# A change to a kernel

A Trainium2 kernel in Tile. Each change is traced through the code before it is run; then its result is given, and at the end why.

## The inputs

From the reference program:

~~~python
D_MODEL = 2048
BATCH = 1
SEQ = 1024
DEPTH = 1
D_MIX = D_MODEL
POOL_WIDTH = D_MIX // 2
SSM_WIDTH = D_MIX - POOL_WIDTH
POOL_WINDOWS = (2, 4, 8, 16)
N_POOL_GROUPS = len(POOL_WINDOWS)
POOL_GROUP = POOL_WIDTH // N_POOL_GROUPS
SSM_GROUP = 16
N_SSM_GROUPS = SSM_WIDTH // SSM_GROUP
SSM_STATE = 64
PLE_DIM = 256
EPS = 1e-6
DT_MIN = 1e-3
DT_MAX = 1e-1
A_RE_MAX = -1e-4
kernel_name = "hybrid_pool_s5_parallel_heads"
_drawn_inputs = setup_inputs
def setup_inputs(seed: int = 0) -> dict:
    key = jax.random.key(seed)
    ks = jax.random.split(key, 20)
    f32 = jnp.float32
    n = lambda k, shape, s: jax.random.normal(k, shape, f32) * s
    x = jax.random.normal(ks[0], (BATCH, SEQ, D_MODEL), f32)
    p = jax.random.normal(ks[1], (DEPTH, BATCH, SEQ, PLE_DIM), f32)
    norm_gain = 1.0 + n(ks[2], (DEPTH, D_MODEL), 0.02)
    w_in = n(ks[3], (DEPTH, D_MODEL, 2 * D_MIX), D_MODEL ** -0.5)
    w_pool = n(ks[4], (DEPTH, N_POOL_GROUPS, POOL_GROUP, POOL_GROUP), POOL_GROUP ** -0.5)
    pool_scale = 1.0 + n(ks[5], (DEPTH, POOL_WIDTH), 0.02)
    a_re = -0.5 + n(ks[6], (DEPTH, N_SSM_GROUPS, SSM_STATE), 0.01)
    a_im = (math.pi * jnp.arange(SSM_STATE, dtype=f32))[None, None, :] + n(
        ks[7], (DEPTH, N_SSM_GROUPS, SSM_STATE), 0.01)
    log_dt = jax.random.uniform(ks[8], (DEPTH, N_SSM_GROUPS), f32,
                                math.log(DT_MIN), math.log(DT_MAX))
    b_scale = (2.0 * SSM_GROUP) ** -0.5
    b_re = n(ks[9], (DEPTH, N_SSM_GROUPS, SSM_STATE, SSM_GROUP), b_scale)
    b_im = n(ks[10], (DEPTH, N_SSM_GROUPS, SSM_STATE, SSM_GROUP), b_scale)
    c_scale = SSM_STATE ** -0.5
    c_re = n(ks[11], (DEPTH, N_SSM_GROUPS, SSM_GROUP, SSM_STATE), c_scale)
    c_im = n(ks[12], (DEPTH, N_SSM_GROUPS, SSM_GROUP, SSM_STATE), c_scale)
    d_skip = n(ks[13], (DEPTH, SSM_WIDTH), 1.0)
    w_glu = n(ks[14], (DEPTH, SSM_WIDTH, 2 * SSM_WIDTH), SSM_WIDTH ** -0.5)
    w_out = n(ks[15], (DEPTH, D_MIX, D_MODEL), D_MIX ** -0.5)
    w_ple = n(ks[16], (DEPTH, PLE_DIM, D_MODEL), PLE_DIM ** -0.5)
    w_ple_gate = n(ks[17], (DEPTH, D_MODEL, D_MODEL), D_MODEL ** -0.5)
    final_gain = 1.0 + n(ks[18], (D_MODEL,), 0.02)
    return {"x": x, "p": p, "norm_gain": norm_gain, "w_in": w_in, "w_pool": w_pool,
            "pool_scale": pool_scale, "a_re": a_re, "a_im": a_im, "log_dt": log_dt,
            "b_re": b_re, "b_im": b_im, "c_re": c_re, "c_im": c_im, "d_skip": d_skip,
            "w_glu": w_glu, "w_out": w_out, "w_ple": w_ple, "w_ple_gate": w_ple_gate,
            "final_gain": final_gain}
def setup_inputs(seed=0):
    import zlib
    import numpy as np
    out = dict(_drawn_inputs(seed))
    spreads = {}
    factors = {'norm_gain': 5.666,
     'pool_scale': 22.026,
     'a_re': 64.0,
     'a_im': 41.92,
     'log_dt': 42.184,
     'b_re': 58.896,
     'b_im': 58.88,
     'c_re': 59.28,
     'c_im': 58.264,
     'final_gain': 8.054,
     'p': 7.946,
     'w_ple': 7.938,
     'w_ple_gate': 8.0}
    for name, (base, spread) in spreads.items():
        noise = np.random.default_rng([zlib.crc32(name.encode()), seed]).standard_normal(out[name].shape)
        drawn = base * np.exp(spread * noise) if base else spread * noise
        out[name] = __import__('jax').numpy.asarray(drawn.astype(out[name].dtype))
    for name, factor in factors.items():
        out[name] = (out[name] * factor).astype(out[name].dtype)
    return out
~~~

## The kernel

This version passes the check below. Parts that the changes do not touch are left out, as marked.

~~~python
from contextlib import ExitStack
import concourse.bass as bass
import concourse.tile as tile
from concourse import mybir
from concourse._compat import with_exitstack
from concourse.masks import make_identity
F32 = mybir.dt.float32
F32R = mybir.dt.float32r
I32 = mybir.dt.int32
AF = mybir.ActivationFunctionType
ALU = mybir.AluOpType
PSUM = bass.MemoryType.PSUM
DRAM = bass.MemoryType.DRAM
P = 128
L = 1024
HT = 512
D = 2048
KD = D // P
W = 1024
# ... lines 20 to 22 left out
C = 16
T = 8
# ... lines 25 to 34 left out
def hybrid_trunk(ctx: ExitStack, tc: tile.TileContext, x, p, norm_gain, w_in, w_pool, pool_scale,
# ... lines 36 to 38 left out
    sp = nc.sync
# ... lines 40 to 48 left out
    w_glu = w_glu[0].rearrange("(k p) c -> p k c", p=P)
    w_out = w_out[0].rearrange("(k p) c -> p k c", p=P)
    w_ple = w_ple[0].rearrange("(k p) c -> p k c", p=P)
    w_ple_gate = w_ple_gate[0].rearrange("(k p) c -> p k c", p=P)
    cst = ctx.enter_context(tc.tile_pool(name="cst", bufs=1))
    s_p = ctx.enter_context(tc.tile_pool(name="s_p", bufs=32))
    q_p = ctx.enter_context(tc.tile_pool(name="q_p", bufs=2))
    r_p = ctx.enter_context(tc.tile_pool(name="r_p", bufs=3))
    w_p = ctx.enter_context(tc.tile_pool(name="w_p", bufs=NW))
    st_p = ctx.enter_context(tc.tile_pool(name="st_p", bufs=11))
    mm_p = ctx.enter_context(tc.tile_pool(name="mm_p", bufs=4, space=PSUM))
    aux_p = ctx.enter_context(tc.tile_pool(name="aux_p", bufs=4, space=PSUM))
    dr = ctx.enter_context(tc.tile_pool(name="dr", bufs=1, space=DRAM))
    ctx.enter_context(tc.manual_schedule())
    xT_d = dr.tile([D, L], F32, name="xT_d")
    u_d = dr.tile([W, T, NC], F32, name="u_d")
    g_d = dr.tile([W, T, NC], F32, name="g_d")
    sg_d = dr.tile([W, L], F32, name="sg_d")
# ... lines 67 to 73 stand in the diff
    K_d = dr.tile([G * C * P + P], F32, name="K_d")
    def st(dt=F32, shape=(P, HT), name="st"):
        return st_p.tile(list(shape), dt, tag="st", name=name)
    def slot(name):
        return s_p.tile([P, 2, HT], F32R, tag="S", name=name)
    def aux(name="aux"):
        return aux_p.tile([P, HT], F32, tag="aux", name=name)
    def f(ap):
        return ap.bitcast(F32)
    def tt(eng, o, a, b, op):
        eng.tensor_tensor(out=o, in0=a, in1=b, op=op)
    def ts(eng, o, a, s1, op0, s2=None, op1=None):
        if op1 is None:
            eng.tensor_scalar(out=o, in0=a, scalar1=s1, scalar2=None, op0=op0)
        else:
            eng.tensor_scalar(out=o, in0=a, scalar1=s1, scalar2=s2, op0=op0, op1=op1)
    def stt(o, a, s, b, op0, op1):
        dve.scalar_tensor_tensor(out=o, in0=a, scalar=s, in1=b, op0=op0, op1=op1)
    ident = cst.tile([P, P], F32, name="ident")
# ... lines 93 to 95 left out
    inv = cst.tile([P, 16], F32, name="inv")
# ... lines 97 to 105 left out
    AR = cst.tile([P, 64], F32, name="AR")
# ... lines 107 to 112 left out
    same = cst.tile([64, C], F32, name="same")
# ... lines 114 to 120 left out
    ssq = cst.tile([P, 2, 4, 9], F32, name="ssq")
    rs4 = cst.tile([P, 2, 4], F32, name="rs4")
    chunks = []
    steps = []
    def chunk(ap, nk):
        chunks.append({"ap": ap, "nk": nk, "raw": None, "last": None})
        return len(chunks) - 1
    def step(ch, kk, mats, pre=(), post=()):
# ... lines 129 to 131 left out
    def wide_step(ch, mats, post=()):
        if ch is not None:
            chunks[ch]["last"] = len(steps)
        steps.append({"ch": ch, "kk": None, "mats": mats, "pre": [], "post": list(post),
                      "w": None, "nw": 0 if ch is None else 2, "dur": 0.64 * len(mats)})
    acts = {}
    banks = {}
    bg = []
    clock = [0.0, 0.0]
    late = []
    def store(o, i, n=1):
        late.append([n, o, i])
# ... lines 144 to 151 left out
        ch["raw"] = r_p.tile([P, 4, P], F32, tag="raw", name="raw")
# ... lines 153 to 155 left out
        sp.dma_start(out=o, in_=ch["ap"])
# ... lines 157 to 172 left out
        raw = chunks[sd["ch"]]["raw"][:, sd["kk"]:sd["kk"] + 2]
        w = w_p.tile([P, 2, 2, P], F32R, tag="w", name="w")
        act.copy(out=w[:, 0], in_=raw)
        tt(dve, w[:, 1], raw, f(w[:, 0]), ALU.subtract)
        sd["w"] = w
    def split_wide(raw):
        hi, lo = (w_p.tile([P, 2, 2, P], F32R, tag="w", name="w").rearrange(
            "p a b c -> p (a b c)") for _ in range(2))
        act.copy(out=hi, in_=raw)
        tt(dve, lo, raw, f(hi), ALU.subtract)
        return hi, lo
# ... lines 184 to 209 left out
        for key, ks, start, stop in sd["mats"]:
            if start:
                banks[key] = mm_p.tile([P, HT], F32, tag="mm", name="mm")
# ... lines 213 to 252 left out
    def block(wap, ks, halves, akey, bkey, post):
        n = len(ks)
        for c0 in range(0, n, 4):
            nk = min(4, n - c0)
            ch = chunk(wap[:, c0:c0 + nk], nk)
            for kk in range(0, nk, 2):
                k = c0 + kk
                mats = [((bkey, h), [(akey(ks[k + i]), h) for i in range(2)], k == 0, k + 2 == n)
                        for h in halves]
                last = k + 2 == n
                step(ch, kk, mats, post=[(lambda h=h: post(h)) for h in halves] if last else ())
# ... lines 264 to 278 stand in the diff
            if c2 == c1 + 256:
                sp.dma_start(out=u["raw"][:, kh].rearrange("p k n c -> p k (n c)"),
                             in_=w[:, k0:k0 + 4, c1:c1 + 512])
            else:
                for n, c in enumerate((c1, c2)):
# ... lines 284 to 290 stand in the diff
                tt(dve, u["t3"], quad(1, 1), quad(0, 1), ALU.subtract)
            elif i == 3:
                tt(dve, quad(0, 1), quad(0, 1), quad(0, 0), ALU.subtract)
            elif i == 4:
                tt(dve, quad(0, 0), quad(0, 0), u["t3"], ALU.add)
            elif i == 8:
                tt(dve, quad(1, 0), quad(1, 0), quad(0, 0), ALU.subtract)
        wq = {"11": lambda: quad(0, 0), "12": lambda: quad(1, 0), "s2": lambda: quad(0, 0),
              "s3": lambda: u["t3"], "s1": lambda: quad(0, 1), "s4": lambda: quad(1, 1),
# ... lines 300 to 302 left out
        s0 = len(steps)
        for i, prod in enumerate(PRODS):
            for b in range(2):
                def src(prod=prod, b=b, i=2 * i + b):
# ... lines 307 to 313 left out
    def pair(src, i, h):
        return src[i * P:(i + 1) * P, h * HT:(h + 1) * HT]
    def sums_load(j, src, kp, pr_):
        q = [s_p.tile([P, 2, HT], F32, tag="S", name="cq") for _ in range(2)]
        cmt["q", j, kp] = q
        for h in range(2):
            for i in range(2):
                sp.dma_start(out=q[h][:, i], in_=pair(src, pr_[i], h))
    def sums_make(j, kp):
        q = cmt.pop(("q", j, kp))
        a11, a12, a21, a22 = q[0][:, 0], q[0][:, 1], q[1][:, 0], q[1][:, 1]
        s1 = st(name="cs")
# ... lines 326 to 331 left out
    def comb_load(j, src, prod, kp, pr_):
        sl = cmt[j, prod, kp] = slot("cb")
        if prod[0] == "s":
            i = cm_d[j, int(prod[1]) - 1, kp * P:(kp + 1) * P]
        else:
            i = pair(src, pr_[int(prod[1]) - 1], int(prod[0]) - 1)
        sp.dma_start(out=f(sl[:, 1]), in_=i)
    def comb_split(slab, j, prod, kp):
        sl = cmt.pop((j, prod, kp))
        acts[slab, prod, kp] = sl
        act.copy(out=sl[:, 0], in_=f(sl[:, 1]))
# ... lines 343 to 354 left out
            t = s_p.tile([P, 4, 256], F32, tag="S", name="xs")
# ... lines 356 to 397 left out
        dg = st(name="dg")
# ... lines 399 to 403 left out
        dg = xq.pop(("dg", h))
# ... lines 405 to 407 left out
        act.copy(out=rstd[:, h * HT:(h + 1) * HT], in_=b)
# ... lines 409 to 411 left out
        def post(h):
            o = st(name="u")
            b = banks.pop((("u", mb), h))
            tt(dve, o.rearrange("p (t k) -> p k t", t=T), b.rearrange("p (k t) -> p k t", t=T),
               rs(h).rearrange("p (k t) -> p k t", t=T), ALU.mult)
            store(u_d[mb * P:(mb + 1) * P, :, h * 64:(h + 1) * 64],
                  o.rearrange("p (t k) -> p t k", t=T))
        return post
    held = []
    def gate_post(nm, mb, dst):
        def post(h):
            b = banks.pop(((nm, mb), h))
            tt(dve, b, b, rs(h), ALU.mult)
            s = st(name="gs")
            act.activation(out=s, in_=b, func=AF.Sigmoid)
            held.append((s, b))
            if h:
                for i in range(2):
                    s, b = held.pop(0)
                    tt(dve, s, s, b, ALU.mult)
                    store(dst[mb * P:(mb + 1) * P, i * HT:(i + 1) * HT], s, 2)
# ... lines 433 to 448 left out
    first = {}
    for h in range(2):
        for c0 in range(0, KD, 4):
# ... lines 452 to 465 left out
    for (h, j), at in first.items():
        at = max(1, at - X1)
# ... lines 468 to 473 left out
        at = first[h, 7] - 4
# ... lines 475 to 477 left out
    for mb in range(NH):
        steps[max(first[1, 0], first[0, 7] - X1 + 8) + mb]["pre"].append(lambda mb=mb: u_scale(mb))
    for mb in range(NH, KW):
        block(in_cols(16 + mb), ALLK, (0, 1), hn_key, ("u", mb), u_post(mb))
    pr = {}
    def wait(n):
        for _ in range(n):
# ... lines 485 to 490 left out
    def ss_prep():
        qa = q_p.tile([P, 4096], F32, tag="Q", name="qa")
        qb = q_p.tile([P, 4096], F32, tag="Q", name="qb")
        PR = qa[:, 0:576].rearrange("p (i g) -> p i g", i=9)
        PI = qa[:, 576:1152].rearrange("p (i g) -> p i g", i=9)
        tmp = qa[:, 1152:2176].rearrange("p (i g) -> p i g", i=16)
        big = qa[:, 2176:3200]
        M1, M2, L1, L2 = (qb[:, i * 1024:(i + 1) * 1024] for i in range(4))
        pr.update(PR=PR, PI=PI, M1=M1.rearrange("p (g c) -> p g c", c=C),
                  M2=M2.rearrange("p (g c) -> p g c", c=C),
                  L1=L1.rearrange("p (g c) -> p g c", c=C),
                  L2=L2.rearrange("p (g c) -> p g c", c=C), qa=qa, qb=qb)
# ... lines 503 to 507 left out
        sp.dma_start(out=tmp[:, 0], in_=log_dt[0].partition_broadcast(P))
        nb = qb[0:64, 0:2048].rearrange("g (q c) -> g q c", c=C)
        for r, src in enumerate((b_re, b_im)):
            sp.dma_start(out=qb[0:64, r * 1024:(r + 1) * 1024],
                         in_=src[0].rearrange("g n c -> g (n c)"))
        yield from wait(NAW)
# ... lines 514 to 540 left out
        yield from wait(4)
# ... lines 542 to 548 left out
            dve.tensor_copy(out=pr["L2"][0:64, :, sl], in_=bv[64:128])
            dve.tensor_copy(out=pr["L2"][64:128, :, sl], in_=bv[0:64])
# ... lines 551 to 554 left out
        yield from wait(4)
# ... lines 556 to 562 left out
        yield from wait(2)
# ... lines 564 to 580 left out
        for lo, n in ((7, 1), (6, 2), (4, 4)):
# ... lines 582 to 615 left out
        yield from wait(13)
# ... lines 617 to 620 left out
    def bc4(v, g0):
        return v[:, g0:g0 + 4].unsqueeze(2).to_broadcast([P, 4, T, C])
    def pw(v, g0, i0):
        return v[:, i0:i0 + T, g0:g0 + 4].rearrange("p i g -> p g i").unsqueeze(3).to_broadcast(
            [P, 4, T, C])
# ... lines 626 to 630 left out
        prev = None
        for g0 in range(0, G + 4, 4):
# ... lines 633 to 653 left out
    def ss_l():
        z = st(name="z")
        pool.memset(z[0:1, 0:P], 0.0)
        sp.dma_start(out=K_d[G * C * P:].unsqueeze(0), in_=z[0:1, 0:P])
        cr = c_re[0].rearrange("g c n -> (g c) n")
        ci = c_im[0].rearrange("g c n -> (g c) n")
        prev = None
        for q in range(5):
            cur = None
            if q < 4:
# ... lines 664 to 669 left out
                cur = q, cn
# ... lines 671 to 682 left out
            prev = cur
            yield
            yield
        m1 = pr["M1"].rearrange("p (q g) c -> p q (g c)", g=4)
        mp = None
        made, now, parts, bank = None, None, None, None
        for g0 in range(0, G + 12, 4):
            if g0 < G:
                m = st(name="lm")
                w = st(name="lw")
# ... lines 693 to 700 stand in the diff
                gp, b = bank
                bank = None
                ks = st(name="ks")[0:64]
                act.copy(out=ks, in_=b[64:128])
                tt(dve, ks, b[0:64], ks, ALU.add)
                kv = ks.rearrange("p (g m) -> p g m", g=4)[:, :, 112:128]
                stt(kv, same.unsqueeze(1).to_broadcast([64, 4, C]), dT[:, gp // 4:gp // 4 + 1], kv,
# ... lines 708 to 714 left out
            if parts:
                gp, hi, lo = parts
# ... lines 717 to 729 left out
            if made:
                gp, m = made
                hi, lo, o = st(F32R, name="lh"), st(F32R, name="ll"), st(name="lo")
# ... lines 733 to 740 left out
            yield from wait(LW)
    V = {}
    def u_rows(dst, g0):
        sp.dma_start(out=dst.rearrange("p (g k) -> p g k", g=4),
                     in_=u_d.rearrange("(g c) t k -> (c t) g k", c=C)[:, g0:g0 + 4])
    def ss_v():
        for i in range(2):
            V[i] = q_p.tile([P, 64, 64], F32, tag="Q", name="V")
        tiles = {}
# ... lines 750 to 760 left out
        for g0 in range(0, G, 4):
# ... lines 762 to 769 left out
            for e in range(2):
                for r in range(2):
                    for hf in range(2):
# ... lines 773 to 776 left out
                        else:
                            act.copy(out=o.rearrange("p k c -> p c k"), in_=i)
                        n += 1
            yield
    def cmul(eng, cur, prev, ar, ai, t1, t2):
        tt(eng, t1, prev, ar, ALU.mult)
        n = len(prev.shape)
        a, b = ("p (r c) -> p r c", 1) if n == 2 else ("p k (r c) -> p k r c", 2)
        sw = prev.rearrange(a, r=2)
        sw = sw[:, ::-1] if n == 2 else sw[:, :, ::-1]
# ... lines 787 to 803 stand in the diff
            cur = V[k // 64][:, k % 64]
            cmul(dve, cur, prev, AR2, AI2, tA, tB)
            if k % 16 == 15:
                a = k - 15
# ... lines 808 to 819 stand in the diff
        tiles = {}
        def ld(g0):
            if g0 >= G:
                return
            ttl, ut, lt = (st(name=nm) for nm in ("yt", "yu", "yl"))
            kr = K_d[g0 * C * P:]
            sp.dma_start(out=ttl.rearrange("p (g m) -> p g m", g=4),
# ... lines 827 to 867 left out
        c0 = 1.5957691216057308
        for g0 in range(0, G, 4):
            lt, ttl, ut, sv = tiles.pop(g0)
            b = aux()
# ... lines 872 to 874 left out
                          start=True, stop=False)
                pe.matmul(out=o, lhsT=lt[:, i * P:(i + 1) * P], rhs=sv[:, i * P:(i + 1) * P],
                          start=False, stop=True)
            del lt, ttl, ut, sv
# ... lines 879 to 887 stand in the diff
            del q
# ... lines 889 to 895 stand in the diff
        yield from both(ss_b(), ss_l())
        yield
# ... lines 898 to 904 stand in the diff
        bg_ssm.clear()
    steps[S0]["pre"].append(lambda: bg.append(ssm()))
    for mb in range(KW):
        block(in_cols(24 + mb), ALLK, (0, 1), hn_key, ("sg", mb), gate_post("sg", mb, sg_d))
    for mb in range(KW):
        block(in_cols(8 + mb), ALLK, (0, 1), hn_key, ("pg", mb), gate_post("pg", mb, pg_d))
    pw_t = {}
    def pool_start(gi):
        pw_t["f", gi] = q_p.tile([P, 4, L], F32, tag="Q", name="pf")
    def v_post(mb):
        def post(h):
            if ("f", mb // 2) not in pw_t:
                pool_start(mb // 2)
            b = banks.pop((("pi", mb), h))
            v = pw_t["f", mb // 2][:, mb % 2, h * HT:(h + 1) * HT]
            tt(dve, v, b, rs(h), ALU.mult)
        return post
    def pool_win(gi, m):
        ft = pw_t["f", gi]
        w = (2, 4, 8, 16)[gi]
        v = ft[:, m]
        src = v
        sh = 1
# ... lines 928 to 943 stand in the diff
            if b < L:
                yield
        if m == 0:
            pw_t["r", gi] = q_p.tile([P, 2, 2, L], F32R, tag="Q", name="pd")
        o = pw_t["r", gi]
        for h in range(2):
            act.copy(out=o[:, m, 0, h * HT:(h + 1) * HT], in_=dst[:, h * HT:(h + 1) * HT])
            tt(dve, o[:, m, 1, h * HT:(h + 1) * HT], dst[:, h * HT:(h + 1) * HT],
               f(o[:, m, 0, h * HT:(h + 1) * HT]), ALU.subtract)
# ... lines 953 to 959 left out
    def ya_post(mb):
        def post(h):
            b = banks.pop((("pm", mb), h))
            g = pgt.pop((mb, h))
            stt(g, b, parT[:, 16 + mb:17 + mb], g, ALU.mult, ALU.mult)
            store(ya_d[mb * P:(mb + 1) * P, h * HT:(h + 1) * HT], g)
        return post
    def in_block(mb, halves=(0, 1)):
# ... lines 968 to 970 left out
    def pool_mm(gi):
        for m in range(2):
            mb = 2 * gi + m
            s0 = len(steps)
            wv = w_pool[gi].rearrange("(k q) c -> q k c", q=P)[:, :, m * P:(m + 1) * P]
            block(wv, [2 * gi, 2 * gi + 1], (0, 1), lambda k: ("pd", k), ("pm", mb), ya_post(mb))
            steps[s0 - 1]["pre"].append(lambda mb=mb: pg_load(mb))
# ... lines 978 to 989 left out
    i_last0 = len(steps)
    in_block(2, (1,))
    in_block(3, (1,))
    i_last1 = len(steps)
# ... lines 994 to 999 left out
    def g_turn(kp, h):
# ... lines 1001 to 1012 left out
        s1, a11, a12, a21 = ygt.pop("s1"), *(ygt.pop(("q", *k)) for k in ((0, 0), (0, 1), (1, 0)))
        s2, s4 = (st(name="cs") for _ in range(2))
# ... lines 1015 to 1021 left out
        sp.dma_start(out=ygt["sg", mb, h], in_=pair(sg_d, mb, h))
    def glu_post(j):
        def post(prod, b):
# ... lines 1025 to 1039 left out
            elif prod == "s4":
                s = st(name="sb")
                act.activation(out=s, in_=banks[name, "a", b], func=AF.Sigmoid)
                t = ygt.pop(("a", mb, 0))
                tt(dve, t, t, s, ALU.mult)
                store(pair(yb_d, mb, 0), t)
            elif prod == "22":
                t = ygt.pop(("a", mb, 1))
                tt(dve, t, banks[name, "e", b], t, ALU.add)
# ... lines 1049 to 1055 stand in the diff
        s0 = unit(u, ("g", j), ("g", 0), glu_post(j))
        gu.append((u, s0))
# ... lines 1058 to 1068 stand in the diff
        steps[at + 3]["pre"].append(lambda i=i: g_turn(i // 2, 1 - i % 2))
    ot = {}
    def o_post(n, cg):
        def post(prod, b):
            name = ("o", n, cg)
            def add(c, h, t):
                pool.dma_start(out=pair(xT_d, 4 * cg + 2 * c + b, h), in_=t, accum_op=ALU.add)
            if prod in ("11", "s2", "s3", "s4"):
                k, c, h = {"11": ("a", 0, 0), "s2": ("a", 0, 1), "s3": ("e", 1, 1),
                           "s4": ("a", 1, 0)}[prod]
                t = ot[c, h, b] = st(name="ot")
                act.copy(out=t, in_=banks[name, k, b])
                if prod == "s4":
                    add(c, h, ot.pop((c, h, b)))
                return
            k, c, h = {"12": ("f", 0, 0), "s1": ("a", 1, 1), "22": ("e", 0, 1)}[prod]
            t = ot.pop((c, h, b))
            tt(dve, t, banks[name, k, b], t, ALU.add)
            add(c, h, t)
        return post
    units = []
    for n in range(2):
        for cg in range(4):
            u = {}
# ... lines 1093 to 1237 stand in the diff
            if c == 2:
                ts(dve, o, o, r, ALU.mult)
            elif c == 3:
                stt(o, o, r, fin["fg"][3], ALU.mult, ALU.mult)
# ... lines 1242 to 1344 stand in the diff
    x_load(0, 0, 0)
    load(0)
    sp.dma_start(out=par, in_=norm_gain[0].rearrange("(k p) -> k p", p=P))
    x_load(0, 0, 1)
# ... lines 1349 to 1351 left out
    sp.dma_start(out=dsk, in_=d_skip[0].rearrange("(k p) -> k p", p=64))
    sp.dma_start(out=psc, in_=pool_scale[0].rearrange("(k p) -> k p", p=P))
# ... lines 1354 to 1362 left out
    def rest():
# ... lines 1364 to 1371 left out
        dve.tensor_reduce(out=same, in_=ident[0:64, 0:64].rearrange("p (g c) -> p c g", c=C),
                          axis=mybir.AxisListType.X, op=ALU.add)
# ... lines 1374 to 1402 left out
~~~

## The check

Each version is built for the chip and then run in the instruction-level simulator with its race detector on. The run must end, and the outputs must be finite and agree with the reference within bounds. A version can fail by a data race, a semaphore race, a deadlock, NaN or inf, wrong values, a read of memory that it has not written, or a refusal by the build. The simulator fills memory that was never written with NaN and refuses most reads of bytes that still belong to an earlier tile. Tile gives a tile its slot at its first write; tiles of one tag take their slots in the order in which the code first writes them, while other ready work may be reordered; a deadlock over slots is found when the kernel is built.

## Change 1, to the kernel above

~~~diff
--- before.py
+++ after.py
@@ -67,7 +67,11 @@
     pg_d = dr.tile([W, L], F32, name="pg_d")
     ya_d = dr.tile([W, L], F32, name="ya_d")
     yb_d = dr.tile([W, L], F32, name="yb_d")
-    cm_d = dr.tile([3, 4, 4 * P, HT], F32, name="cm_d")
+    cm_d = dr.tile([5, 4, 4 * P, HT], F32, name="cm_d")
+    e_d = dr.tile([3 * HT, L], F32, name="e_d")
+    en_d = dr.tile([L, HT], F32, name="en_d")
+    ps_d = dr.tile([3 * HT, L], F32, name="ps_d")
+    z_d = dr.tile([3 * HT, L], F32, name="z_d")
     gq_d = dr.tile([W, L], F32, name="gq_d")
     B_d = dr.tile([P, G, P], F32, name="B_d")
     L_d = dr.tile([P, G, P], F32, name="L_d")
@@ -264,15 +268,7 @@
     def mm():
         return mm_p.tile([P, HT], F32, tag="mm", name="mm")
     PRODS = ("11", "12", "s2", "s3", "s1", "s4", "22")
-    def unit_load(u, w, ks, c1, c2, small=False):
-        if small:
-            u["q"] = [[s_p.tile([P, 4, 256], F32, tag="S", name="wq") for _ in range(2)]
-                      for _ in range(2)]
-            for n, c in enumerate((c1, c2)):
-                for kh in range(2):
-                    sp.dma_start(out=u["q"][kh][n],
-                                 in_=w[:, ks + 4 * kh:ks + 4 * kh + 4, c:c + 256])
-            return
+    def unit_load(u, w, ks, c1, c2):
         u["raw"] = q_p.tile([P, 2, 4, 2, 256], F32, tag="Q", name="wq")
         for kh in range(2):
             k0 = ks + 4 * kh
@@ -284,7 +280,7 @@
                     sp.dma_start(out=u["raw"][:, kh, :, n], in_=w[:, k0:k0 + 4, c:c + 256])
     def unit(u, name, slab, post):
         def quad(kh, n):
-            return u["q"][kh][n] if "q" in u else u["raw"][:, kh, :, n]
+            return u["raw"][:, kh, :, n]
         def sums(i):
             if i == 2:
                 u["t3"] = s_p.tile([P, 4, 256], F32, tag="S", name="t3")
@@ -693,8 +689,8 @@
                 mv = m.rearrange("p (g i c) -> p g i c", g=4, i=T)
                 wv = w.rearrange("p (g i c) -> p g i c", g=4, i=T)
                 tt(dve, mv, bc4(pr["L1"], g0), pw(pr["PR"], g0, 1), ALU.mult)
-                tt(pool, wv, bc4(pr["L2"], g0), pw(pr["PI"], g0, 1), ALU.mult)
-                tt(pool, m, m, w, ALU.add)
+                tt(dve, wv, bc4(pr["L2"], g0), pw(pr["PI"], g0, 1), ALU.mult)
+                tt(dve, m, m, w, ALU.add)
                 now = g0, m
                 del m, w
             if bank:
@@ -787,17 +783,19 @@
         tt(eng, t2.rearrange(a, r=2), sw, ai.rearrange(a, r=2), ALU.mult)
         tt(eng, cur, cur, t1, ALU.add)
         tt(eng, cur, cur, t2, ALU.add)
-    def bulk(eng, cur, prev):
+    def bulk(cur, prev):
         n = cur.shape[1]
         t1 = st(name="t1")[:, 0:n * 64].rearrange("p (k c) -> p k c", c=64)
         t2 = st(name="t2")[:, 0:n * 64].rearrange("p (k c) -> p k c", c=64)
-        cmul(eng, cur, prev, AR.unsqueeze(1).to_broadcast([P, n, 64]),
+        cmul(dve, cur, prev, AR.unsqueeze(1).to_broadcast([P, n, 64]),
              AI.unsqueeze(1).to_broadcast([P, n, 64]), t1, t2)
     def ss_scan():
         for j in range(8):
             v = V[j // 4][:, (j % 4) * 16:(j % 4) * 16 + 16]
-            bulk(pool if j % 2 else dve, v[:, 1::2], v[:, 0::2])
+            bulk(v[:, 1::2], v[:, 0::2])
             yield
+            if j % 2:
+                yield
         yield
         for k in range(3, NC, 2):
             prev = V[(k - 2) // 64][:, (k - 2) % 64]
@@ -808,12 +806,14 @@
                 v = V[a // 64]
                 a %= 64
                 if a:
-                    bulk(pool, v[:, a:a + 16:2], v[:, a - 1:a + 14:2])
+                    bulk(v[:, a:a + 16:2], v[:, a - 1:a + 14:2])
                 else:
-                    bulk(pool, v[:, 2:16:2], v[:, 1:14:2])
+                    bulk(v[:, 2:16:2], v[:, 1:14:2])
                     if k > 64:
-                        bulk(pool, v[:, 0:1], V[0][:, 63:64])
+                        bulk(v[:, 0:1], V[0][:, 63:64])
             if k % 4 == 3:
+                yield
+            if k % 16 == 15:
                 yield
         yield
     def ss_y():
@@ -879,9 +879,8 @@
             shift(g0 + 4)
             q = st(name="yq")
             act.activation(out=q, in_=b, func=AF.Square)
-            ts(dve, q, q, c0 * 0.044715, ALU.mult, c0, ALU.add)
-            tt(dve, q, q, b, ALU.mult)
-            act.activation(out=q, in_=q, func=AF.Sigmoid)
+            stt(q, q, 1 / 0.044715, b, ALU.add, ALU.mult)
+            act.activation(out=q, in_=q, func=AF.Sigmoid, scale=c0 * 0.044715)
             tt(dve, q, q, b, ALU.mult)
             store(g_d.rearrange("(g c) t k -> (c t) g k", c=C)[:, g0:g0 + 4],
                   q.rearrange("p (g k) -> p g k", g=4))
@@ -889,7 +888,8 @@
             yield
             mask_t(g0 + 4)
             ld(g0 + 8)
-            yield
+            if g0 % 8 == 0:
+                yield
     bg_ssm = [1]
     def ssm():
         yield from ss_prep()
@@ -898,7 +898,7 @@
         yield from ss_v()
         y = ss_y()
         for i, _ in enumerate(ss_scan()):
-            if i in (20, 22):
+            if i in (31, 34):
                 next(y)
             yield
         yield from y
@@ -928,16 +928,16 @@
         i = 0
         while sh < w:
             dst = ft[:, 2 + i % 2]
-            tt(pool, dst[:, sh:], src[:, sh:], src[:, :L - sh], ALU.add)
-            pool.tensor_copy(out=dst[:, 0:sh], in_=src[:, 0:sh])
+            tt(dve, dst[:, sh:], src[:, sh:], src[:, :L - sh], ALU.add)
+            dve.tensor_copy(out=dst[:, 0:sh], in_=src[:, 0:sh])
             src = dst
             sh *= 2
             i += 1
             if sh < w:
                 yield
         dst = ft[:, 2 + i % 2]
-        tt(pool, dst[:, 0:w], src[:, 0:w], inv[:, 0:w], ALU.mult)
-        tt(pool, dst[:, 0:w], dst[:, 0:w], v[:, 0:w], ALU.subtract)
+        tt(dve, dst[:, 0:w], src[:, 0:w], inv[:, 0:w], ALU.mult)
+        tt(dve, dst[:, 0:w], dst[:, 0:w], v[:, 0:w], ALU.subtract)
         yield
         for a, b in ((w, HT), (HT, L)):
             stt(dst[:, a:b], src[:, a:b], 1.0 / w, v[:, a:b], ALU.mult, ALU.subtract)
@@ -1049,7 +1049,50 @@
                 tt(dve, t, t, ygt.pop(("b", mb, 1)), ALU.mult)
                 store(pair(yb_d, mb, 1), t)
         return post
+    hl = {}
+    def p_load(k, h):
+        hl["p", k, h] = st(name="pl")
+        sp.dma_start(out=hl["p", k, h].rearrange("q (t c) -> q t c", t=4),
+                     in_=p[h * HT:(h + 1) * HT, k * P:(k + 1) * P].rearrange(
+                         "(t q) c -> q t c", q=P))
+    def p_proc(k, h):
+        t = hl.pop(("p", k, h))
+        b = aux()
+        for i in range(4):
+            pe.transpose(b[:, i * P:(i + 1) * P], t[:, i * P:(i + 1) * P], ident)
+        sl = slot("p")
+        acts[("p", k), h] = sl
+        act.copy(out=sl[:, 0], in_=b)
+        tt(dve, sl[:, 1], b, f(sl[:, 0]), ALU.subtract)
+    def e_post(m):
+        def post(h):
+            t = st(name="et")
+            act.copy(out=t, in_=banks.pop((("em", m), h)))
+            store(pair(e_d, m, h), t)
+        return post
+    def en_post(h, tb):
+        t = st(name="et")
+        act.copy(out=t, in_=banks.pop(("en", h, tb)))
+        store(en_d[h * HT + tb * P:h * HT + (tb + 1) * P], t)
+    def tok(tb):
+        return slice(tb * P, (tb + 1) * P)
+    def p_key(k):
+        return ("p", k)
     assert len(steps) == i_last1
+    for m in range(12):
+        if m == 8:
+            pool_mm(1)
+        block(w_ple[:, :, m * P:(m + 1) * P], [0, 1], (0, 1), p_key, ("em", m), e_post(m))
+    for h in range(2):
+        for k in range(2):
+            wide_step(chunk(w_ple[:, k, 3 * HT:], 4),
+                      [(("en", h, tb), mm, (("p", k), h), tok(tb), None, k == 0, k == 1)
+                       for tb in range(4)],
+                      post=[lambda tb=tb, h=h: en_post(h, tb) for tb in range(4)] if k else ())
+    for i in range(4):
+        steps[i_last0 - 6 + 3 * i]["pre"].append(lambda i=i: p_load(i % 2, i // 2))
+        steps[i_last0 + 1 + 3 * i]["pre"].append(lambda i=i: p_proc(i % 2, i // 2))
+    i_glu = len(steps)
     gu = []
     for j in range(4):
         u = {}
@@ -1058,11 +1101,9 @@
         for b in range(2):
             for at, h in ((1, 0), (7, 1)):
                 steps[s0 + at + b]["pre"].append(lambda mb=2 * j + b, h=h: sg_load(mb, h))
-        if j == 0:
-            pool_mm(1)
-    for i, at in enumerate((i_last0, gu[0][1] + 9, gu[1][1] + 1, gu[2][1] + 2)):
+    for i, at in enumerate((i_glu - 6, i_glu - 1, gu[1][1] + 2, gu[2][1] + 2)):
         steps[at]["pre"].append(lambda u=gu[i][0], i=i: unit_load(
-            u, w_glu, 0, 256 * i, W + 256 * i, i == 0))
+            u, w_glu, 0, 256 * i, W + 256 * i))
     for i in range(8):
         at = i_g + 5 * i
         steps[at]["pre"].append(lambda i=i: g_load(i // 2, 1 - i % 2))
@@ -1093,145 +1134,167 @@
             s0 = unit(u, ("o", n, cg), ("y", n), o_post(n, cg))
             units.append((u, s0))
     i_c = units[0][1]
+    zt = {}
+    def z_load(src, mb, h, key):
+        zt[key, mb, h] = st(name="z" + key)
+        sp.dma_start(out=zt[key, mb, h], in_=pair(src, mb, h))
+    def gate_out(n, mb, h, t):
+        if n == 0:
+            store(pair(ps_d, mb, h), t)
+            return
+        act.activation(out=t, in_=t, func=AF.Sigmoid)
+        tt(dve, t, t, zt.pop(("e", mb, h)), ALU.mult)
+        pool.dma_start(out=pair(z_d, mb, h), in_=t, accum_op=ALU.add)
+    def n_post(n, cg):
+        def post(prod, b):
+            name = ("n", n, cg)
+            k, c, h, first, last = {
+                "11": ("a", 0, 0, 1, 0), "12": ("f", 0, 0, 0, 1), "s2": ("a", 0, 1, 1, 0),
+                "s3": ("e", 1, 1, 1, 0), "s1": ("a", 1, 1, 0, 1), "s4": ("a", 1, 0, 1, 1),
+                "22": ("e", 0, 1, 0, 1)}[prod]
+            mb = 4 * cg + 2 * c + b
+            if first and n == 0:
+                t = zt["s", mb, h] = st(name="zs")
+                act.copy(out=t, in_=banks[name, k, b])
+            else:
+                t = zt["s", mb, h]
+                tt(dve, t, banks[name, k, b], t, ALU.add)
+            if last:
+                gate_out(n, mb, h, zt.pop(("s", mb, h)))
+        return post
+    for n in range(2):
+        for cg in range(3):
+            u = {}
+            s0 = unit(u, ("n", n, cg), ("h", n), n_post(n, cg))
+            units.append((u, s0))
+            if n:
+                for at, c, h, key in ((0, 0, 0, "s"), (2, 0, 0, "e"), (4, 0, 1, "s"),
+                                      (6, 1, 1, "s"), (8, 1, 1, "e"), (10, 1, 0, "s"),
+                                      (11, 1, 0, "e"), (12, 0, 1, "e")):
+                    for b in range(2):
+                        steps[s0 + at + b - 2]["pre"].append(
+                            lambda mb=4 * cg + 2 * c + b, h=h, key=key: z_load(
+                                ps_d if key == "s" else e_d, mb, h, key))
+    for cg in range(3):
+        steps[units[5 + cg][1] + 8]["pre"].append(lambda cg=cg: sp.dma_start(
+            out=z_d[cg * HT:(cg + 1) * HT], in_=xT_d[cg * HT:(cg + 1) * HT]))
     i_d = len(steps)
     for i, (u, s0) in enumerate(units):
         at = (units[i - 1] if i else gu[3])[1] + 2
-        steps[at]["pre"].append(lambda u=u, i=i: unit_load(
-            u, w_out, 8 * (i // 4), 512 * (i % 4), 512 * (i % 4) + 256))
+        ul = ((w_out, 8 * (i // 4), 512 * (i % 4)) if i < 8 else
+              (w_ple_gate, 8 * ((i - 8) // 3), 512 * ((i - 8) % 3)))
+        steps[at]["pre"].append(lambda u=u, ul=ul: unit_load(u, *ul, ul[2] + 256))
     prs = [(kp, kp + 4) for kp in range(4)]
-    for j, src in ((0, ya_d), (1, yb_d)):
+    srcs = {0: ya_d, 1: yb_d, 2: gq_d, 3: xT_d[0:W], 4: xT_d[W:]}
+    for j, s0, d in ((0, gu[1][1], 6), (1, i_c, 7), (3, units[6][1] - 3, 4), (4, units[8][1], 6)):
         for kp in range(4):
-            at = gu[1][1] + 4 + 6 * kp if j == 0 else i_c + 4 + 7 * kp
-            steps[at]["pre"].append(lambda j=j, src=src, kp=kp: sums_load(j, src, kp, prs[kp]))
+            at = s0 + 4 + d * kp
+            steps[at]["pre"].append(lambda j=j, kp=kp: sums_load(j, srcs[j], kp, prs[kp]))
             steps[at + 5]["pre"].append(lambda j=j, kp=kp: sums_make(j, kp))
-    for j, src, s0 in ((0, ya_d, gu[3][1]), (1, yb_d, units[3][1]), (2, gq_d, None)):
+    slabs = {0: ("y", 0), 1: ("y", 1), 2: ("g", 0), 3: ("h", 0), 4: ("h", 1)}
+    for j, s0 in ((0, gu[3][1]), (1, units[3][1]), (2, None), (3, units[7][1]),
+                  (4, units[10][1])):
         for i, prod in enumerate(PRODS):
             for kp in range(4):
+                n = 4 * i + kp
                 if s0 is not None:
                     at = s0 + 2 * i + 4 + kp // 2
-                elif i < 3:
-                    at = i_last0 + 4 + 4 * i + kp
+                elif n < 12:
+                    at = i_last0 + 5 + n
                 else:
-                    at = i_last1 + 1 + 2 * (i - 3) + kp // 2 + (i == 6)
-                steps[at - 2]["pre"].append(lambda j=j, src=src, prod=prod, kp=kp: comb_load(
-                    j, src, prod, kp, prs[kp]))
+                    at = i_last1 + 2 + (n - 12)
+                steps[at - 2]["pre"].append(lambda j=j, prod=prod, kp=kp: comb_load(
+                    j, srcs[j], prod, kp, prs[kp]))
                 steps[at + (j == 2)]["pre"].append(lambda j=j, prod=prod, kp=kp: comb_split(
-                    ("g" if j == 2 else "y", j % 2), j, prod, kp))
-    hl = {}
-    def h_load(k, h):
-        hl[k, h] = st(name="hl")
-        sp.dma_start(out=hl[k, h], in_=xT_d[k * P:(k + 1) * P, h * HT:(h + 1) * HT])
-    def h_split(k, h):
-        t = hl.pop((k, h))
-        sl = slot("h")
-        acts[("h", k), h] = sl
-        act.copy(out=sl[:, 0], in_=t)
-        tt(dve, sl[:, 1], t, f(sl[:, 0]), ALU.subtract)
-    def p_load(k, h):
-        hl["p", k, h] = st(name="pl")
-        sp.dma_start(out=hl["p", k, h].rearrange("q (t c) -> q t c", t=4),
-                     in_=p[h * HT:(h + 1) * HT, k * P:(k + 1) * P].rearrange(
-                         "(t q) c -> q t c", q=P))
-    def p_proc(k, h):
-        t = hl.pop(("p", k, h))
-        b = aux()
-        for i in range(4):
-            pe.transpose(b[:, i * P:(i + 1) * P], t[:, i * P:(i + 1) * P], ident)
-        sl = slot("p")
-        acts[("p", k), h] = sl
-        act.copy(out=sl[:, 0], in_=b)
-        tt(dve, sl[:, 1], b, f(sl[:, 0]), ALU.subtract)
+                    slabs[j], j, prod, kp))
     fin = {}
     o4 = cst.tile([P, 2, 4], F32, name="o4")
-    CG = 4
-    GW = D // CG
+    NB = L // P
+    GW = HT
     def fg_load():
         t = cst.tile([P, L], F32, tag="rs", name="fg")
         sp.dma_start(out=t, in_=final_gain[0:L].partition_broadcast(P))
-        fin["fg"] = [t[:, 0:GW], t[:, GW:]] + [st(name="fg") for _ in range(2)]
+        t2 = s_p.tile([P, 2, GW], F32, tag="S", name="fg")
+        fin["fg"] = [t[:, 0:GW], t[:, GW:], t2[:, 0], t2[:, 1]]
         for i in range(2):
             sp.dma_start(out=fin["fg"][2 + i],
                          in_=final_gain[L + i * GW:L + (i + 1) * GW].partition_broadcast(P))
-    def nat(h, tb):
-        return fin["nat", h][tb // 2][:, tb % 2]
-    def hs_pre(k, h):
-        hs = st(name="hs")
-        a = acts[("h", k), h]
-        tt(pool, hs, f(a[:, 0]), f(a[:, 1]), ALU.add)
-        fin["hs", k, h] = hs
-    def back(k, h):
-        if k == 0:
-            fin["nat", h] = [q_p.tile([P, 2, D], F32, tag="Q", name="nat") for _ in range(2)]
-        hs = fin.pop(("hs", k, h))
-        if k % 4 == 0:
-            fin["b"] = [aux("bk") for _ in range(4)]
-        for tb in range(4):
-            pe.transpose(fin["b"][tb][:, (k % 4) * P:(k % 4 + 1) * P],
-                         hs[:, tb * P:(tb + 1) * P], ident)
-    def back_copy(cg, h):
-        for tb in range(4):
-            o = nat(h, tb)[:, cg * GW:(cg + 1) * GW]
-            if tb % 2:
-                dve.tensor_copy(out=o, in_=fin["b"][tb])
-            else:
-                act.copy(out=o, in_=fin["b"][tb])
-        del fin["b"]
-    def sig(cg, h, tb, part=slice(0, HT)):
+    def wl_load(k):
+        fin["wl", k] = r_p.tile([P, 4, P], F32, tag="raw", name="raw").rearrange("p a c -> p (a c)")
+        sp.dma_start(out=fin["wl", k], in_=w_ple_gate[:, k, 3 * GW:])
+    def wl_split(k):
+        raw = fin.pop(("wl", k))
+        sl = slot("wl")
+        acts["wl", k] = sl[:, 0], sl[:, 1]
+        act.copy(out=sl[:, 0], in_=raw)
+        tt(dve, sl[:, 1], raw, f(sl[:, 0]), ALU.subtract)
+    def rows4(src, g, tb):
+        return src[4 * g * P:4 * (g + 1) * P, tok(tb)].rearrange("(k q) t -> q k t", q=P)
+    def h_load(tb, g):
+        fin["h", tb, g] = slot("h")
+        sp.dma_start(out=f(fin["h", tb, g][:, 1]).rearrange("p (k t) -> p k t", k=4),
+                     in_=rows4(xT_d, g, tb))
+    def h_split(tb, g):
+        sl = fin.pop(("h", tb, g))
+        for i in range(4):
+            acts["h", tb, 4 * g + i] = sl[:, :, i * P:(i + 1) * P]
+        act.copy(out=sl[:, 0], in_=f(sl[:, 1]))
+        tt(dve, sl[:, 1], f(sl[:, 1]), f(sl[:, 0]), ALU.subtract)
+    def zn_load(tb, g):
+        fin["z", tb, g] = st(name="zn")
+        sp.dma_start(out=fin["z", tb, g].rearrange("p (k t) -> p k t", k=4),
+                     in_=rows4(xT_d if g == 3 else z_d, g, tb))
+    def en_load(tb):
+        fin["en", tb] = st(name="en")
+        sp.dma_start(out=fin["en", tb], in_=en_d[tok(tb)])
+    def nat(tb):
+        if ("nat", tb // 2) not in fin:
+            fin["nat", tb // 2] = q_p.tile([P, 2, D], F32, tag="Q", name="nat")
+        return fin["nat", tb // 2][:, tb % 2]
+    def sq_of(tb):
+        return ssq[:, tb // 4, tb % 4]
+    def z_turn(tb, g):
+        z = fin.pop(("z", tb, g))
+        b = aux("bk")
+        for i in range(4):
+            pe.transpose(b[:, i * P:(i + 1) * P], z[:, i * P:(i + 1) * P], ident)
+        if g == 3:
+            fin["hb", tb] = b
+            return
+        act.activation(out=z, in_=b, func=AF.Square, accum_out=sq_of(tb)[:, g:g + 1])
+        tt(dve, nat(tb)[:, g * GW:(g + 1) * GW], b, fin["fg"][g], ALU.mult)
+    def join(tb, part=slice(0, GW)):
         if part.start == 0:
             fin["s", tb] = st(name="sig")
-        b = banks.pop(("dg", cg, h, tb, part.start))
-        act.activation(out=fin["s", tb][:, part], in_=b[:, part], func=AF.Sigmoid)
-    def join(cg, h, tb, part=slice(0, HT)):
         s = fin["s", tb][:, part]
-        tt(dve, s, banks["dp", cg, h, tb][:, part], s, ALU.mult)
-        o = nat(h, tb)[:, cg * GW + part.start:cg * GW + part.stop]
-        tt(dve, o, s, o, ALU.add)
-    def squares(cg, h, tb):
-        o = nat(h, tb)[:, cg * GW:(cg + 1) * GW]
-        act.activation(out=fin.pop(("s", tb)), in_=o, func=AF.Square,
-                       accum_out=ssq[:, h, tb, cg:cg + 1])
-        if not (h and cg == CG - 1):
-            tt(pool, o, o, fin["fg"][cg], ALU.mult)
-    def norm(h, tb):
-        r = o4[:, h, tb:tb + 1]
-        dve.tensor_reduce(out=r, in_=ssq[:, h, tb, 0:CG], axis=mybir.AxisListType.X, op=ALU.add)
+        act.activation(out=s, in_=banks.pop(("dg", tb, part.start))[:, part], func=AF.Sigmoid)
+        tt(dve, s, s, fin["en", tb][:, part], ALU.mult)
+        o = nat(tb)[:, 3 * GW + part.start:3 * GW + part.stop]
+        tt(dve, o, fin["hb", tb][:, part], s, ALU.add)
+        c = 3 + part.start // 256
+        act.activation(out=s, in_=o, func=AF.Square, accum_out=sq_of(tb)[:, c:c + 1])
+    def final(tb):
+        n = nat(tb)
+        r = o4[:, tb // 4, tb % 4:tb % 4 + 1]
+        dve.tensor_reduce(out=r, in_=sq_of(tb)[:, 0:4], axis=mybir.AxisListType.X, op=ALU.add)
         ts(dve, r, r, 1.0 / D, ALU.mult, EPS, ALU.add)
         tt(pool, r, r, mhalf[:, 0:1], ALU.pow)
-        return r
-    def final(h):
-        for tb in range(4):
-            r = norm(h, tb)
-            for j in range(2):
-                o = nat(h, tb)[:, j * 1024:(j + 1) * 1024]
-                if j:
-                    act.activation(out=o, in_=o, func=AF.Identity, scale=r)
-                else:
-                    ts(dve, o, o, r, ALU.mult)
-            store(out[h * HT + tb * P:h * HT + (tb + 1) * P], nat(h, tb))
-            yield
-    def last(tb):
-        n = nat(1, tb)
-        r = norm(1, tb)
         o = n[:, 3 * GW:]
         stt(o, o, r, fin["fg"][3], ALU.mult, ALU.mult)
         act.activation(out=n[:, 0:2 * GW], in_=n[:, 0:2 * GW], func=AF.Identity, scale=r)
         o = n[:, 2 * GW:3 * GW]
         ts(dve, o, o, r, ALU.mult)
-        sp.dma_start(out=out[HT + tb * P:HT + (tb + 1) * P], in_=n)
+        store(out[tok(tb)], n)
     def last_part(i):
-        part = slice(i * 256, (i + 1) * 256)
-        sig(3, 1, 3, part)
-        join(3, 1, 3, part)
-        n = nat(1, 3)
-        o = n[:, 3 * GW + part.start:3 * GW + part.stop]
-        act.activation(out=fin["s", 3][:, part], in_=o, func=AF.Square,
-                       accum_out=ssq[:, 1, 3, 3 + i:4 + i])
+        tb = NB - 1
+        join(tb, slice(i * 256, (i + 1) * 256))
+        n = nat(tb)
         r = o4[:, 1, 3:4]
         if i == 0:
-            dve.tensor_reduce(out=r, in_=ssq[:, 1, 3, 0:4], axis=mybir.AxisListType.X, op=ALU.add)
+            dve.tensor_reduce(out=r, in_=sq_of(tb)[:, 0:4], axis=mybir.AxisListType.X, op=ALU.add)
             ts(dve, r, r, 1.0 / D, ALU.mult, EPS, ALU.add)
             return
-        stt(r, ssq[:, 1, 3, 4:5], 1.0 / D, r, ALU.mult, ALU.add)
+        stt(r, sq_of(tb)[:, 4:5], 1.0 / D, r, ALU.mult, ALU.add)
         tt(pool, r, r, mhalf[:, 0:1], ALU.pow)
         for c in (2, 0, 1, 3):
             o = n[:, c * GW:(c + 1) * GW]
@@ -1242,103 +1305,39 @@
             else:
                 act.activation(out=o, in_=o, func=AF.Identity, scale=r)
             sp.dma_start(out=out[L - P:, c * GW:(c + 1) * GW], in_=o)
-    def wide(cg, h):
-        return w_ple_gate[:, :, cg * GW:(cg + 1) * GW]
-    def tok(tb):
-        return slice(tb * P, (tb + 1) * P)
-    def embed(cg, h):
-        for k in range(2):
-            wide_step(chunk(w_ple[:, k, cg * GW:(cg + 1) * GW], 4),
-                      [(("dp", cg, h, tb), aux, (("p", k), h), tok(tb), None, k == 0, k == 1)
-                       for tb in range(4)])
-    for h in range(2):
-        for cg in range(CG):
-            s0 = len(steps)
-            if h and cg == CG - 1:
-                break
-            for k in range(KD):
-                wide_step(chunk(w_ple_gate[:, k, cg * GW:(cg + 1) * GW], 4),
-                          [(("dg", cg, h, tb, 0), mm, (("h", k), h), tok(tb), None, k == 0,
-                            k == KD - 1) for tb in range(4)],
-                          post=[lambda tb=tb, cg=cg, h=h: sig(cg, h, tb) for tb in range(4)]
-                          if k == KD - 1 else ())
-            embed(cg, h)
-            steps[-1]["post"].extend([lambda tb=tb, cg=cg, h=h: join(cg, h, tb)
-                                      for tb in range(4)])
-            at = s0 + (9 if h and cg == 0 else 2)
-            for i in range(4):
-                k = 4 * cg + i
-                steps[at + i]["pre"].append(lambda k=k, h=h: hs_pre(k, h))
-                steps[at + i + 1]["pre"].append(lambda k=k, h=h: back(k, h))
-            steps[at + 5]["pre"].append(lambda cg=cg, h=h: back_copy(cg, h))
-    i_e = len(steps)
-    cg = CG - 1
-    for tb in range(4):
-        for part in ([slice(0, HT)] if tb < 3 else [slice(0, 256), slice(256, HT)]):
+    i_t = []
+    for tb in range(NB):
+        i_t.append(len(steps))
+        for part in ([slice(0, HT)] if tb < NB - 1 else [slice(0, 256), slice(256, HT)]):
             for c0 in range(0, KD, 4):
-                wide_step(None, [(("dg", cg, 1, tb, part.start), mm, (("h", c0 + i), 1), tok(tb),
+                wide_step(None, [(("dg", tb, part.start), mm, ("h", tb, c0 + i), slice(0, P),
                                   ("wl", c0 + i), c0 + i == 0, c0 + i == KD - 1, part)
                                  for i in range(4)])
-            if tb == 3:
-                steps[-1]["post"].append(lambda i=part.start // 256: last_part(i))
+            steps[-1]["post"].append((lambda tb=tb: join(tb)) if tb < NB - 1 else
+                                     (lambda i=part.start // 256: last_part(i)))
+    s_l = units[-1][1]
+    for k in range(KD):
+        at = s_l + 2 + 3 * k // 4
+        steps[at]["pre"].append(lambda k=k: wl_load(k))
+        steps[at + 2]["pre"].append(lambda k=k: wl_split(k))
+    steps[i_t[0] - 2]["pre"].append(fg_load)
+    for tb in range(NB):
+        for g in range(4):
+            at = s_l + 10 + g if tb == 0 else i_t[0] + g - 2 if tb == 1 else i_t[tb - 2] + g
+            steps[at]["pre"].append(lambda tb=tb, g=g: h_load(tb, g))
+            at = max(at + 3, i_t[tb - 1] + g) if tb else s_l + 13
+            steps[at]["pre"].append(lambda tb=tb, g=g: h_split(tb, g))
+            if tb == 0:
+                at = i_t[0] + {3: 1, 0: 2, 1: 3, 2: 4}[g]
             else:
-                steps[-1]["post"].append(lambda tb=tb: sig(cg, 1, tb))
-                if tb:
-                    steps[-1]["post"].extend([lambda tb=tb: join(cg, 1, tb),
-                                              lambda tb=tb: squares(cg, 1, tb),
-                                              lambda tb=tb: last(tb)])
-        if tb == 0:
-            embed(cg, 1)
-            steps[-1]["post"].extend([lambda: join(cg, 1, 0), lambda: squares(cg, 1, 0),
-                                      lambda: last(0)])
-    for i in range(4):
-        k = 4 * cg + i
-        steps[i_e - 4 + i]["pre"].append(lambda k=k: hs_pre(k, 1))
-        steps[i_e + 1 + i // 2]["pre"].append(lambda k=k: back(k, 1))
-    steps[i_e + 3]["pre"].append(lambda: back_copy(cg, 1))
-    for n in range(2 * CG - 1):
-        for tb in range(4):
-            steps[i_d + 18 * (n + 1) + tb // 2]["pre"].append(
-                lambda n=n, tb=tb: squares(n % CG, n // CG, tb))
-    wl = {}
-    def wl_load(k):
-        wl[k] = st(name="wlr")
-        sp.dma_start(out=wl[k], in_=w_ple_gate[:, k, cg * GW:])
-    def wl_split(k):
-        raw = wl.pop(k)
-        if k < 14:
-            sl = slot("wl")
-            hi, lo = sl[:, 0], sl[:, 1]
-        elif k == 14:
-            hi, lo = st(F32R, name="wlh"), st(F32R, name="wll")
-        else:
-            acts["wl", k] = split_wide(raw)
-            return
-        acts["wl", k] = hi, lo
-        act.copy(out=hi, in_=raw)
-        tt(dve, lo, raw, f(hi), ALU.subtract)
-    i_d1 = i_d + 18 * CG
-    for k in range(KD):
-        at = i_d1 + 2 + 3 * k if k < 14 else i_d1 + 48 + 2 * (k - 14)
-        steps[at]["pre"].append(lambda k=k: wl_load(k))
-        steps[min(at + 3, i_e) if k < 15 else i_e]["pre"].append(lambda k=k: wl_split(k))
-    steps[i_d + 6]["pre"].append(fg_load)
-    steps[i_d1 + 2]["pre"].append(lambda: bg.append(final(0)))
-    u7 = units[7][1]
-    for k in range(2):
-        steps[u7 - 4 + k]["pre"].append(lambda k=k: p_load(k, 0))
-        steps[u7 + 2 + k]["pre"].append(lambda k=k: p_proc(k, 0))
-    for k in range(KD):
-        at = u7 + 5 + 2 * k // 3 if k < 12 else i_d + 1 + k - 12
-        steps[at - 3 if k < 12 else at]["pre"].append(lambda k=k: h_load(k, 0))
-        steps[at if k < 12 else at + 3]["pre"].append(lambda k=k: h_split(k, 0))
-    for k in range(2):
-        steps[i_d1 - 12 + 2 * k]["pre"].append(lambda k=k: p_load(k, 1))
-        steps[i_d1 - 9 + 2 * k]["pre"].append(lambda k=k: p_proc(k, 1))
-    for k in range(KD):
-        at = i_d + 10 + 3 * k if k < 14 else i_d1 - 13 + (k - 14) * 2
-        steps[at]["pre"].append(lambda k=k: h_load(k, 1))
-        steps[at + 2]["pre"].append(lambda k=k: h_split(k, 1))
+                at = i_t[tb] + g + (tb == 1)
+                if (tb, g) == (1, 3):
+                    at -= 1
+            steps[at - 3]["pre"].append(lambda tb=tb, g=g: zn_load(tb, g))
+            steps[at]["pre"].append(lambda tb=tb, g=g: z_turn(tb, g))
+        steps[i_t[tb]]["pre"].append(lambda tb=tb: en_load(tb))
+        if tb < NB - 1:
+            steps[i_t[tb + 1] + 2]["pre"].append(lambda tb=tb: final(tb))
     par = st(name="par")[0:16, 0:P]
     psc = st(name="psc")[0:8, 0:P]
     dsk = st(name="dsk")[0:16, 0:64]
~~~

### Trace

1. Hunks in order.
 - DRAM: `cm_d` gets 5 leading entries; new `e_d`, `en_d`, `ps_d`, `z_d`.
 - `unit_load`/`quad`: the `small` form in tag S goes; every unit uses tag Q (2 slots).
 - `ss_l`, `bulk`, `pool_win`: Pool operations become Vector operations, and the scan gets more yields.
 - `ss_y`: the GELU algebra and yields change, and `next(y)` moves to 31 and 34.
 - After `glu_post`: p handling, 12 `em` blocks, 4 `en` wide steps; `pool_mm(1)` moves among them.
 - New units `("n", n, cg)`, `z_load`, `gate_out`, copies xT_d→z_d, and sums/combs for j=3,4.
 - The tail becomes eight token blocks using tags S, raw, st, Q, aux and mm.

2. GELU. `stt(q, q, 1 / 0.044715, b, ALU.add, ALU.mult)` gives b³ + b/0.044715. The sigmoid scale `c0 * 0.044715` gives c0(0.044715b³ + b), the old argument. Only `b` is in PSUM, so the one-PSUM-input limit for VectorE holds. Values agree.

3. Scan. Yields before the k loop are 8+4+1 = 13. Old i=20 fell at k=47. New i=31 is 18 yields into the loop: five per 16 of k gives k=63, after that group's `bulk`. Old 22 was k=55; new 34 is k=71. `y` starts later in k than before, so no state it reads has lost its producer. The scan gains 12 yields and `ss_y` loses 8. Whether `g_d` is finished at `i_g` depends on background-driving lines left out.

4. Does unit 0 now collide with the pool tiles in tag Q? After `i_last1` come 8 em steps (two k, one step each), 2 steps of `pool_mm(1)`, 4 em and 4 en: `i_glu = i_last1 + 18`. Unit 0 loads at `i_glu - 6`, which is i_last1+12, after the pool matmuls at +8 and +9, the last readers of `pd`. Unit 1 loads at `i_glu - 1`, and `pf` is read only by `pool_win`. The slots come free. Whether `pool_win(1, ...)` is always done by i_last1+8 depends on how `bg` is driven, which is left out; its loop for gi=1 is short (sh = 1, 2).

5. Tag S around i_last0. The h=1 hn half holds 16 of 32. `p_proc` at +1, +4, +7, +10 takes 4, and the first 12 g combs are loaded at +3..+14: 16+4+12 = 32, as the old 4 weight tiles plus 12. From i_last1 the hn slots are free; 16 more combs give 28+4 = 32. The p slots' last readers are the en steps ending at i_glu-1, h=0 first, so unit 0's `t3` has a slot to come. Exact fit, no cycle seen.

6. en. `(("p", k), h)` with `tok(tb)` is tokens as stationary; the moving weights are `w_ple[:, k, 3 * HT:]`, 512 columns. Four mm banks per h, 4 bufs; k=1's posts copy them out. The store goes to rows `h * HT + tb * P`. The `em` blocks write e_d rows 0..1535 for m=0..11, exactly its size.

7. Are xT_d sums read too early? j=3 reads blocks kp and kp+4, at units[6]+1+4kp. Block 4 is unit 5, c=0, b=0; its last add is "22" at step 12, i.e. units[6]-2. That is three steps earlier, and `add` issues its DMA inside the post rather than through `late`. kp=1 at +5 follows units[6]-1. For s2 kp=3 the sum is made at units[7]+4 and loaded at units[7]+7, 3 steps for the late store; the store lines are left out. j=4 loads from units[8]+4, after unit 7. `cm_d` index 4 is inside 5.

8. Tag S for j=3 with d=4: load kp=1 at +5 precedes make kp=0 at +6. The y slab is 28, two cq pairs 4, making 32; `t3` could make 33. Does that lock? `t3` is read by sums 4 and products 6 and 7, whose splits need only earlier loads. The waiting load therefore waits on work that does not depend on it: a stall. How far the splits run ahead is left out, so even 33 is not certain.

9. n units. Product map: (0,0) by 11,12; (0,1) by s2,22; (1,1) by s3,s1; (1,0) by s4 alone, the same banks as `o_post`. At n=0 `first` copies from the bank; at n=1 `zt["s"]` is loaded two steps ahead: (0,0) at -2+b, (0,1) at 2+b, (1,1) at 4+b, (1,0) at 8+b. The e loads precede `last` in each case: 0+b for step 2, 6+b for 8, 9+b for 10, 10+b for 12. ps_d from unit 8 is read before unit 11, three units later. At step 10 about 7 st tiles are live, up to 11 with stragglers, of 11.

10. z_d. The copy of rows cg is at units[5+cg]+8, and xT_d rows cg are final after units[4+cg]; accumulation begins in unit 11. Each block (mb,h) is added once. Accumulates beside another access of the same bytes lose data unless the earlier semaphore is waited on, per the Trainium skill's DMA page; here the accesses are traced copy, add, read on one Tile tensor, so Tile puts the waits. tb=0 needs only h=0 columns, last added at "s4", while `zn_load(0, 2)` is at i_t[0]+1.

11. Raw tag (3 bufs): wl loads at 2,2,3,4,5,5,6..., splits two later. Step 5: split 2, then load 4 and 5, leaving 3,4,5 live. The append order puts earlier splits first. It fits.

12. Tail S: wl 16, fg 1, h for three tb 12, total 29. At s_l+13: 14 wl, 4 h(tb0), 2 h(tb1) and 1 fg against 24 freed plus 4. `h_load(0, 3)` at s_l+13 is appended before its split. `acts["h", tb, k]` is a 128-column view indexed by `slice(0, P)`.

13. nat: tb pairs, 4 tiles over 2 slots; nat for tb 4,5 is first written at i_t[4], and `final(1)` at i_t[2]+2 ends tb 0,1. `fin` keeps references, but the old `fin["nat", 0]` was also kept while two more tiles were taken, and releases follow accessors. hb is made by i_t[tb]+3, before the join post. Squares 0..2 are taken before `fg`, 3 (and 4 for tb=7) in `join`; `final` applies fg[3] only to the last part. Values are consistent.

14. Weighing: no fault follows from the printed lines. The riskiest access is z_d, copied, accumulated and re-read; `z_d[cg * HT:(cg + 1) * HT]` at units[5+cg]+8 lies after the last add to xT_d and before unit 11, which closes it. What remains is exact-fit S allocation and unseen background pacing. The forecast is a pass.

Verdict before the run: it passes the check (chance of passing: 72 in 100).

### Result

The version passed the check. It also gave the right result on a Trainium2 chip.

## Why change 1 passed

A near version deadlocked:

~~~text
DeadlockException: Deadlock detected!
Tile wlr_13953 (needed by I-13954, InstDMACopy from kernel.py::1223) is waiting for a slot of tag 'st' of pool 'st_p' (bufs=11); all of that tag's slots are held by fg_13833, fg_13834, wlr_13894, wlr_13921, wlr_13951, ze_13889, ze_13916, ze_13943, zs_13695, zs_13720, zs_13887.
If the tiles on a line above must be live at the same time, raise bufs= for their tag or give some of them another tag.
  line 1396, in kernel: with _tile.TileContext(nc) as tc:
~~~

From that version to this one:

~~~diff
--- before.py
+++ after.py
@@ -1171,7 +1171,7 @@
                 for at, c, h, key in ((0, 0, 0, "s"), (2, 0, 0, "e"), (4, 0, 1, "s"),
                                       (6, 1, 1, "s"), (8, 1, 1, "e"), (10, 1, 0, "s"),
-                                      (10, 1, 0, "e"), (12, 0, 1, "e")):
+                                      (11, 1, 0, "e"), (12, 0, 1, "e")):
                     for b in range(2):
-                        steps[s0 + at + b - 3]["pre"].append(
+                        steps[s0 + at + b - 2]["pre"].append(
                             lambda mb=4 * cg + 2 * c + b, h=h, key=key: z_load(
                                 ps_d if key == "s" else e_d, mb, h, key))
@@ -1215,10 +1215,11 @@
         t = cst.tile([P, L], F32, tag="rs", name="fg")
         sp.dma_start(out=t, in_=final_gain[0:L].partition_broadcast(P))
-        fin["fg"] = [t[:, 0:GW], t[:, GW:]] + [st(name="fg") for _ in range(2)]
+        t2 = s_p.tile([P, 2, GW], F32, tag="S", name="fg")
+        fin["fg"] = [t[:, 0:GW], t[:, GW:], t2[:, 0], t2[:, 1]]
         for i in range(2):
             sp.dma_start(out=fin["fg"][2 + i],
                          in_=final_gain[L + i * GW:L + (i + 1) * GW].partition_broadcast(P))
     def wl_load(k):
-        fin["wl", k] = st(name="wlr")
+        fin["wl", k] = r_p.tile([P, 4, P], F32, tag="raw", name="raw").rearrange("p a c -> p (a c)")
         sp.dma_start(out=fin["wl", k], in_=w_ple_gate[:, k, 3 * GW:])
     def wl_split(k):
@@ -1317,8 +1318,8 @@
     s_l = units[-1][1]
     for k in range(KD):
-        at = s_l + 1 + 3 * k // 4
+        at = s_l + 2 + 3 * k // 4
         steps[at]["pre"].append(lambda k=k: wl_load(k))
-        steps[at + 3]["pre"].append(lambda k=k: wl_split(k))
-    steps[s_l + 6]["pre"].append(fg_load)
+        steps[at + 2]["pre"].append(lambda k=k: wl_split(k))
+    steps[i_t[0] - 2]["pre"].append(fg_load)
     for tb in range(NB):
         for g in range(4):
~~~

The tightest place is tag `st` (11 slots) in the last `n` unit. There `z_load` keeps "zs" and "ze" tiles alive until `gate_out` has consumed them. The near version also put the `wlr` staging tiles and two long-lived `fg` tiles in `st`, with `fg_load` at `s_l + 6`. Its message lists 3 zs, 3 ze, 3 wlr and 2 fg, 11 in all, with a further `wlr` waiting to be written.

By its printed offsets, step 10 before its products wants 8 z tiles and 2 fg tiles, 10 before any `wlr`. Three `wlr` already make 13. The message names the holders but not the edge that closes the cycle. Likely, releases lay behind the blocked load in program order.

This version stages through `r_p.tile([P, 4, P], F32, tag="raw"`, whose three slots suffice: at `s_l + 5` the split of k=2 is appended before the loads of k=4 and 5, leaving 3, 4 and 5. `t2` takes one `S` tile, and `fg_load` waits until `i_t[0] - 2`. The z loads also start one step later, and "e" for (1,0) one more. At step 10 only 7 z tiles remain in `st`, plus any not yet drained.

The deciding rule comes from the message: live tiles of a tag may not need more than `bufs`. Which of the three edits alone would suffice is not run.

The trace in hindsight. The forecast was right. Steps 9, 11 and 12 decided it together: 7 z tiles in `st` at step 10, three live in `raw`, and `fg` as one tile of `S`; all recount. Step 14 named `z_d` as riskiest, but the near run shows `st` was the nearest break. The result settles the unseen background pacing of steps 3 and 4, the possible 33rd `S` tile of step 8, and step 9's stragglers. Those places, and the late store in step 7, rested on lines left out.

To carry over. When new per-unit loads share a tag with staging and long-lived constants, add up all the tiles live at the busiest step against `bufs`. Check also that each split is issued before the load that reuses its slot.
